# Transformer layer with differential and forgetting attention and product-key experts

A Trainium2 kernel in raw Bass, and a series of changes to it. Each change is traced through the code, then its result is given.

The kernel runs one transformer layer over 512 tokens in four tiles of 128, then a dense evaluation of a product-key expert network over blocks of experts. One Python list, `order`, names the pieces of work, and TensorE, the Scalar engine and the Vector engine each walk it in their own instruction stream. For every tile, keys and routes are chosen, copied to `slot`, and turned into one-hot matrices in a small `onehot` ring; TensorE multiplies these in groups of G4 = 4 tokens into `Y`, the Scalar engine copies the result to one half of `gbuf`, and a DMA issued by GpSimd stores each block of GT = 32 tokens to `gate_map`. PSUM regions `SC`, `TR`, `OV` and `Y` and the spans of `arena` are reused throughout. All ordering between engines and DMAs comes from counted semaphores.

## The inputs

The reference program's inputs, by name, type and shape:

~~~text
x: float32 [1, 512, 1024]
meta_tokens: float32 [16, 1024]
norm_mix_g: float32 [1, 1024]
w_in: float32 [1, 1024, 5128]
b_gate: float32 [1, 2048]
b_forget: float32 [1, 8]
diff_qnorm_g: float32 [1, 64]
diff_knorm_g: float32 [1, 64]
diff_lambda: float32 [1, 4, 64]
diff_subln_g: float32 [1, 128]
fox_qnorm_g: float32 [1, 64]
fox_knorm_g: float32 [1, 64]
w_branch_diff: float32 [1, 512, 1024]
w_branch_fox: float32 [1, 512, 1024]
w_out: float32 [1, 1024, 1024]
norm_ffn_g: float32 [1, 1024]
peer_w_q: float32 [1, 1024, 2048]
peer_subkeys: float32 [1, 8, 2, 128, 128]
peer_u: float32 [1, 16384, 1024]
peer_v: float32 [1, 16384, 1024]
~~~

## The kernel

This version passes the check below. Parts that the changes do not touch are left out, as marked.

~~~python
from contextlib import ExitStack
import concourse.bass as bass
from concourse import mybir
ALU = mybir.AluOpType
ACT = mybir.ActivationFunctionType
AX = mybir.AxisListType
F32 = mybir.dt.float32
F32R = mybir.dt.float32r
BF16 = mybir.dt.bfloat16
U32 = mybir.dt.uint32
P = 128
D = 1024
KD = D // P
SEQ = 512
N_META = 16
NT = SEQ // P
KEYS = SEQ + N_META
CHUNK = 64
EPS = 1e-6
LAMBDA_INIT = 0.2
ROPE_THETA = 10000.0
DH, DV, DPAIRS = 64, 128, 4
N_DIFF, N_FOX = 4, 8
W = 512
DQ, DK, DVO, FQ, FK, FV = (i * W for i in range(6))
FF = 6 * W
GATES = FF + N_FOX
PH, NKEYS, TOPK = 8, 128, 16
SLOTS = PH * TOPK
WSLOTS = 4
WK = 2
GT = 32
GBLK = SEQ // GT
G4 = 4
EB = 4
NB = NKEYS // EB
LOWEST = -3.0e38
MASKED = -1.0e30
C_ID, C_TRI, C_MASKD, C_MASKF, C_W = 0, P, 2 * P, 3 * P, 4 * P
K_MIXG, K_FQG, K_FKG, K_SUB, K_ROW0, K_ROW1, K_LSEL, K_LNEG, K_FFNG = 0, 8, 9, 10, 11, 12, 13, 21, 29
K_W = 37
R_QG, R_KG, R_LAM, R_W = 0, DH, 2 * DH, 6 * DH
def build(nc, x, meta, w_in, b_gate, b_forget, w_bd, w_bf, w_out, w_pq, subkeys_t, u_t, v,
          table, cols, rows, rope, gate_map, out):
    with ExitStack() as ctx:
        def sb(name, shape, dt=F32):
            return ctx.enter_context(nc.sbuf_tensor(name, shape, dt))
        def sem(name):
            return ctx.enter_context(nc.semaphore(name))
        h2T_at, ARENA = 36864, 36864 + KD * SEQ
        arena = sb("arena", [P, ARENA])
        base = nc.sbuf_base - 4 * ARENA
        spans = {}
        def carve(names, at=0):
            for name, n in names:
                spans[name] = arena[:, at:at + n]
                at += n
            assert at <= h2T_at
        def over(name, at, dims, dt=F32):
            return nc.alloc_sbuf_tensor_at(name, [P, *dims], dt, offset=base + 4 * at)[:]
        carve((("kT", 2 * DPAIRS * KEYS), ("V", 2 * (NT + 1) * W), ("hT", KD * KEYS), ("wring", WSLOTS * WK * W),
               ("subk", 2 * PH * NKEYS), ("work", 6144), ("onehot", 2 * G4 * 2 * P), ("gbuf", 2 * NKEYS * GT)))
        kT = spans["kT"].rearrange("p (b j k) -> p b j k", b=2, j=DPAIRS)
        V = spans["V"].rearrange("p (b s w) -> p b s w", b=2, s=NT + 1)
        hT = spans["hT"].rearrange("p (k q) -> p k q", k=KD)
        wring = spans["wring"].rearrange("p (s k w) -> p s k w", s=WSLOTS, k=WK)
        subk = spans["subk"].rearrange("p (n k) -> p n k", n=2 * PH)
        work = spans["work"]
        gbuf = spans["gbuf"].rearrange("p (b e t) -> p b e t", b=2, e=NKEYS)
        onehot = spans["onehot"].rearrange("p (b x c k) -> p b x c k", b=2, x=G4, c=2)
        at = {}
        end = 0
        for name, n in (("u", EB * D), ("u_hi", EB * D), ("h_hi", KD * SEQ), ("w0", EB * SEQ), ("w_hi0", EB * SEQ),
                        ("w1", EB * SEQ), ("w_hi1", EB * SEQ), ("v0", EB * W), ("v_hi0", EB * W), ("v1", EB * W),
                        ("v_hi1", EB * W), ("g0", EB * SEQ), ("g1", EB * SEQ)):
            at[name] = end
            end += n
        assert end <= h2T_at
        u_whole = over("u_whole", at["u"], [EB, KD, P])
# ... lines 80 to 130 left out
        PT = [work[:, 3648 + i * 640:3648 + (i + 1) * 640] for i in range(2)]
# ... lines 132 to 160 left out
        SC = ctx.enter_context(nc.psum_tensor("SC", [P, 4 * W], F32))
        TR = ctx.enter_context(nc.psum_tensor("TR", [P, W], F32))
        OV = ctx.enter_context(nc.psum_tensor("OV", [P, W], F32))
        Y = ctx.enter_context(nc.psum_tensor("Y", [P, D], F32))
        def bank(i):
            return SC[:, i * W:(i + 1) * W]
        def part_bank(o):
            return (TR[:, :], OV[:, :], Y[:, 0:W], Y[:, W:2 * W])[o % 4]
        def meta_T(c):
            b = (c % 2) * 2 * W
            return SC[0:N_META, b + 640:b + 640 + P]
# ... lines 172 to 223 left out
        pqT_psum = sem("pqT_psum")
        pqT_copied = sem("pqT_copied")
        key_scores = sem("key_scores")
        keys_taken = sem("keys_taken")
        gate_shift = sem("gate_shift")
        gate_exp = sem("gate_exp")
        route_ready = sem("route_ready")
        slot_psum = sem("slot_psum")
        slot_ready = sem("slot_ready")
        onehot_ready = sem("onehot_ready")
        gmap_psum = sem("gmap_psum")
        gmap_copied = sem("gmap_copied")
        gmap_stored = [sem(f"gmap_stored{i}") for i in range(2)]
        h_high = sem("h_high")
        h_split = sem("h_split")
        u_landed = [sem(f"u_landed{i}") for i in range(EB)]
        u_high = sem("u_high")
        u_split = sem("u_split")
        v_landed = [sem(f"v_landed{i}") for i in range(2)]
# ... lines 243 to 252 left out
        out_stored = sem("out_stored")
        N_CONST = 10
        KV = [DK, FK, DVO, FV]
        tiles = [(s * P, P) for s in range(NT)] + [(SEQ, N_META)]
        NKT = len(tiles)
        PASSES = [(NT, 0), (1, 2, 3)]
        KV = [DK, FK, DVO, FV]
        front = ([("q", 0), ("q", 1), ("qT", 0), ("qT", 1)] + [("unit", u) for u in range(12)] + [("heads_out", 0)]
                 + [("gate", n) for n in range(4)] + [("yT", 0), ("yT", 1)]
                 + [("branch", n) for n in range(4)] + [("merge", 0), ("out", 0), ("out", 1), ("h2", 0), ("h2T", 0)]
                 + [p for n in range(4) for p in (("pq", n), ("keys", n), ("route", n))])
        cost = {"kv": 20, "kT": 4, "forget": 8, "q": 8, "qT": 3, "unit": 5, "heads_out": 5, "gate": 7, "yT": 2,
                "branch": 4, "merge": 5, "out": 7, "h2": 4, "h2T": 3, "pq": 7, "keys": 9, "route": 8, "dense": 5}
        def kv_pieces(p):
            return [("kv", (p, 0)), ("kT", (p, 0)), ("kv", (p, 1)), ("kT", (p, 1)), ("kv", (p, 2)), ("kv", (p, 3)),
                    ("forget", p)]
        def gates_and_front(t):
            pieces = []
            if t + 1 < NT:
                pieces = (kv_pieces(1) if t == 0 else []) + front
            else:
                pieces = [("dense", j) for j in range(-1, EB)]
            groups = P // G4
            total, done, e, order = sum(cost[k] for k, _ in pieces), 0, 0, [("slots", t, 0)]
            for k, a in pieces:
                done += cost[k]
                order.append((k, t + 1, a))
                e1 = groups * done // total
                if e1 > e:
                    order.append(("gmap", t, (e, e1)))
                    e = e1
            if e < groups:
                order.append(("gmap", t, (e, groups)))
            return order
        order = [(k, 0, a) for k, a in kv_pieces(0) + front]
        for t in range(NT):
            order += gates_and_front(t)
        all_chunks, first_chunk = [], {}
        def add_group(key, w, c0, k_tiles):
            v = w.rearrange("(k p) n -> p k n", p=P)
            first_chunk[key] = len(all_chunks)
            all_chunks.extend(v[:, k:k + WK, c0:c0 + W] for k in range(0, k_tiles, WK))
        for k, t, a in order:
            if k == "kv":
                add_group((k, a), w_in, KV[a[1]], KD)
            elif k == "q":
# ... lines 299 to 307 left out
        def group_done(k_tiles, *key):
            return first_chunk[key] + k_tiles // WK
        def kv_item(p, g, i):
            return (0 if p == 0 else 4 * len(PASSES[0])) + g * len(PASSES[p]) + i
        def kv_bank(p, g, i):
            return kv_item(p, g, i) % 4
# ... lines 314 to 320 left out
        V_ITEMS = [0, 2 * len(PASSES[0])]
# ... lines 322 to 327 left out
        N_LOADS = 13
        CONSTS = 16 * N_LOADS
        N_GROUPS = SEQ // G4
# ... lines 331 to 333 left out
        def _(sp):
            def load_x(i, t):
                c0, r = tiles[t]
                src = x[c0:c0 + r, :] if t < NT else meta
                sp.dma_start(xin[i % 2][0:r, :], src).then_inc(x_in[i % 2], 16)
            def load_chunk(n):
                if n >= WSLOTS:
                    sp.wait_ge(chunk_done, n - WSLOTS + 1)
                sp.dma_start(wring[:, n % WSLOTS, :, :], all_chunks[n]).then_inc(w_in_sem[n % WSLOTS], 16)
# ... lines 343 to 364 left out
            def load_u(b, j):
                if not (isinstance(b, int) and b == 0):
                    sp.wait_ge(pre_ready, b * EB + (j + 1 - EB))
                sp.dma_start(u_whole[:, j, :, :], u_t[b * EB + j]).then_inc(u_landed[j], 16)
            def load_v(b, h):
                if not (isinstance(b, int) and b == 0):
                    sp.wait_ge(part_ready, b * (2 * NT) + (NT * (h + 1) - 2 * NT))
                sp.dma_start(v_whole[h], v_t[b][:, :, h * W:(h + 1) * W]).then_inc(v_landed[h], 16)
            def load_g(b, parity):
                if not (isinstance(b, int) and b < 2):
                    sp.wait_ge(w_gated, b * EB - EB)
                sp.dma_start(gates[parity].rearrange("p b j t -> p b (j t)"), gate_map_t[b]).then_inc(g_landed[parity], 16)
# ... lines 377 to 390 left out
            load_u(1, 1)
            sp.wait_ge(slot_ready, NT)
            load_v(0, 0)
            for i in range(2):
                sp.wait_ge(gmap_stored[i], 16 * (GBLK // 2))
            load_g(0, 0)
            load_g(1, 1)
# ... lines 398 to 411 left out
        def _(pe):
            idm = ident[:, 0:P]
            tri = ident[:, P:2 * P]
            def use_chunks(key, k_tiles, lhs, acc, bias=None):
                if bias is not None:
                    nc.tensor.matmul(acc, *bias, start=True, stop=False)
                for j in range(k_tiles // WK):
                    n = first_chunk[key] + j
                    pe.wait_ge(w_in_sem[n % WSLOTS], 16 * (n // WSLOTS + 1))
                    for i in range(WK):
                        k = j * WK + i
                        mm = nc.tensor.matmul(acc, lhs(k), wring[:, n % WSLOTS, i, :],
                                              start=(k == 0 and bias is None), stop=(k == k_tiles - 1))
                    mm.then_inc(chunk_done, 1)
            def turn(dst, src, r=P):
                for j in range(src.shape[-1] // P):
                    mm = nc.tensor.transpose(dst[:, j * P:j * P + r], src[0:r, j * P:(j + 1) * P], ident[0:r, 0:r])
                return mm
            def headsT(key, r):
                i = head_no[key]
                pe.wait_ge(heads_ready, i + 1)
                if i >= 1:
                    pe.wait_ge(qk_ready, i)
                turn(TR, heads[i % 2], r).then_inc(headsT_ready, 1)
            def kv(t, a):
                p, g = a
                key_tiles = PASSES[p]
                for j in range(KD // WK):
                    n = first_chunk[("kv", a)] + j
                    pe.wait_ge(w_in_sem[n % WSLOTS], 16 * (n // WSLOTS + 1))
                    for i, s in enumerate(key_tiles):
                        c0, r = tiles[s]
                        m = kv_item(p, g, i)
                        first = kv_item(p, 0, 0)
                        if j == 0 and m - 4 >= first:
                            g4, i4 = divmod(m - 4 - first, len(key_tiles))
                            if g4 < 2:
                                pe.wait_ge(heads_ready, head_no[("k", p, g4, i4)] + 1)
                            else:
                                pe.wait_ge(v_copied, V_ITEMS[p] + (g4 - 2) * len(key_tiles) + i4 + 1)
                        for b in range(WK):
                            k = j * WK + b
                            mm = nc.tensor.matmul(bank(m % 4)[0:r, :], hT[:, k, c0:c0 + r],
                                                  wring[:, n % WSLOTS, b, :], start=(k == 0), stop=(k == KD - 1))
                        if i == len(key_tiles) - 1:
                            mm.then_inc(chunk_done, 1)
                        elif j == KD // WK - 1:
                            mm.then_inc(kv_ready, 1)
            def kT_(t, a):
                p, g = a
                for i, s in enumerate(PASSES[p]):
                    headsT(("k", p, g, i), tiles[s][1])
            def forget(t, p):
                pe.wait_ge(qk_ready, head_no[("k", p, 1, len(PASSES[p]) - 1)] + 1)
                for s in PASSES[p]:
# ... lines 467 to 469 left out
                    for k in range(KD):
                        mm = nc.tensor.matmul(o, hT[:, k, c0:c0 + r], wf[:, k, :], start=False, stop=(k == KD - 1))
                mm.then_inc(f_ready, 1)
                pe.wait_ge(logf_ready, p + 1)
                for s in PASSES[p]:
# ... lines 475 to 482 left out
                    mm = nc.tensor.matmul(o, tri, logf[:, s, :], start=False, stop=True)
                mm.then_inc(cum_ready, 1)
                pe.wait_ge(cum_copied, p + 1)
                for i, s in enumerate(PASSES[p]):
                    r = tiles[s][1]
                    mm = nc.tensor.transpose(TR[0:16, i * P:i * P + r], cum2[0:r, s, :], ident[0:r, 0:r])
                mm.then_inc(cumT_ready, 1)
            def q(t, g):
                if g == 0 and t < 2:
                    pe.wait_ge(v_copied, 2 * sum(len(x_) for x_ in PASSES[0:t + 1]))
                use_chunks(("q", t, g), KD, lambda k: hT[:, k, t * P:(t + 1) * P], bank(g))
            def qT_(t, g):
                headsT(("q", t, g), P)
            def scores(t, c):
                n, nk = 16 * t + c, (t + 1) * P
                if c >= 2:
                    pe.wait_ge(exp_ready, n - 1)
                if c >= 9 or (c % 2 == 1 and c >= 3):
                    pe.wait_ge(PTm_copied, 12 * t + (c - 5 if c >= 9 else (c - 1) // 2))
                fox = c >= 2 * N_DIFF
                g = c - 8 if fox else (c % 2) * N_DIFF + c // 2
                lo = DH * (g % 2)
                query = qT[fox][lo:lo + DH, g // 2, :]
                b = (c % 2) * 2 * W
                acc, accm = SC[:, b:b + nk], SC[:, b + nk:b + nk + N_META]
                nc.tensor.matmul(acc, query, kT[lo:lo + DH, int(fox), g // 2, 0:nk], start=True, stop=False)
                if fox:
                    nc.tensor.matmul(acc, decL[g // 4][:, g % 4, :], decR[:, 0:nk], start=False, stop=False)
                nc.tensor.matmul(acc[:, nk - P:nk], ident_bf[:, :], mask_bf[:, int(fox), :], start=False, stop=True)
                mm = nc.tensor.matmul(accm, query, kT[lo:lo + DH, int(fox), g // 2, SEQ:KEYS], start=True,
                                      stop=not fox)
                if fox:
                    mm = nc.tensor.matmul(accm, decL[g // 4][:, g % 4, :], decR[:, SEQ:KEYS], start=False, stop=True)
                mm.then_inc(scores_ready, 1)
            def probsT(t, u):
                c = 2 * u + 1 if u < N_DIFF else u + N_DIFF
# ... lines 519 to 526 left out
                turn(TR, pr[:, 0:nk])
                nc.tensor.transpose(meta_T(c), pr[:, nk:nk + N_META], idm).then_inc(PT_ready, 1)
            def pv(t, u):
                n = 12 * t + u
# ... lines 531 to 539 left out
                for s in range(t + 1):
                    nc.tensor.matmul(o, pt[:, s * P:(s + 1) * P], V[:, int(fox), s, h * wv:(h + 1) * wv],
                                     start=(s == 0), stop=False)
                nc.tensor.matmul(o, pt[0:N_META, SEQ:SEQ + P], V[0:N_META, int(fox), NT, h * wv:(h + 1) * wv],
                                 start=False, stop=True).then_inc(pv_done, 1)
            def unit(t, u):
                if u == 0:
                    pe.wait_ge(qk_ready, head_no[("q", t, 1)] + 1)
                    pe.wait_ge(dec_ready, t + 1 + (2 if t else 1))
                    if t >= 1:
                        pe.wait_ge(keys_taken, 4 * t)
                if u < N_DIFF:
                    scores(t, 2 * u)
                    scores(t, 2 * u + 1)
                    if u >= 1:
                        pv(t, u - 1)
                    probsT(t, u)
                    return
                if u == N_DIFF:
                    scores(t, u + N_DIFF)
# ... lines 560 to 565 left out
            def heads_out(t, _):
                pv(t, 11)
            def gate_(t, n):
                use_chunks(("gate", t, n), KD, lambda k: hT[:, k, t * P:(t + 1) * P], bank(n),
                           (ones[32 * n:32 * n + 1, :], bgate[32 * n:32 * n + 1, :]))
            def yT_(t, b):
# ... lines 572 to 576 left out
                turn(TR, (ya, yb)[b]).then_inc(yT_psum, 1)
            def branch(t, n):
                b = n // 2
                pe.wait_ge(yT_ready, 2 * t + b + 1)
                pe.wait_ge(tanh_ready, 4 * t + n + 1)
                use_chunks(("branch", t, n), 4, lambda k: yT[:, b, k, :], bank(n))
            def merge(t, _):
                pe.wait_ge(merged_ready, 2 * t + 2)
                turn(SC, merged).then_inc(mT_psum, 1)
            def out_(t, n):
                pe.wait_ge(mT_ready, t + 1)
                use_chunks(("out", t, n), KD, lambda k: mT[:, k, :], bank(2 + n))
            def h2T_(t, _):
                pe.wait_ge(h2_ready, t + 1)
                turn(SC, h2).then_inc(h2T_psum, 1)
            def pq_(t, n):
                pe.wait_ge(h2T_ready, t + 1)
                if n >= 2:
                    pe.wait_ge(pq_copied, 4 * t + n - 1)
                use_chunks(("pq", t, n), KD, lambda k: h2T[:, k, t * P:(t + 1) * P], bank(2 + n % 2))
            def keys(t, n):
                m = 4 * t + n
                pe.wait_ge(pq_copied, m + 1)
                turn(TR, pq[:, n % 2, :]).then_inc(pqT_psum, 1)
                pe.wait_ge(pqT_copied, m + 1)
                if m >= 1:
                    pe.wait_ge(keys_taken, m)
                for j in range(4):
                    mm = nc.tensor.matmul(OV[:, j * P:(j + 1) * P], pqT[:, j, :], subk[:, 4 * n + j, :],
                                          start=True, stop=True)
                mm.then_inc(key_scores, 1)
            def slots(t, _):
                pe.wait_ge(route_ready, 4 * t + 4)
                pe.wait_ge(pqT_copied, 4 * t + 4)
                for c, src in enumerate((sel[:, 0, :], sel[:, 1, :], gate[:, :])):
                    mm = nc.tensor.transpose(TR[:, c * P:(c + 1) * P], src, idm)
                mm.then_inc(slot_psum, 1)
            def gmap(t, span):
                for m in range(*span):
                    n = t * (P // G4) + m
                    pe.wait_ge(onehot_ready, n + 1)
                    if n >= 2:
                        pe.wait_ge(gmap_copied, n - 1)
                    for i in range(G4):
                        y0 = (n % 2) * W + i * P
                        mm = nc.tensor.matmul(Y[:, y0:y0 + P], onehot[:, n % 2, i, 1, :], onehot[:, n % 2, i, 0, :],
                                              start=True, stop=True)
                    mm.then_inc(gmap_psum, 1)
            def dense_u(b, j):
                pe.wait_ge(u_split, b * EB + (j + 1))
                if not (isinstance(b, int) and b == 0):
                    pe.wait_ge(act_ready, b * EB + (j + 1 - EB))
                for k in range(KD):
                    nc.tensor.matmul(bank(j), u_hi[:, j, k, :], h_hi[:, k, :], start=(k == 0), stop=False)
                    nc.tensor.matmul(bank(j), u_hi[:, j, k, :], h_lo[:, k, :], start=False, stop=False)
                    mm = nc.tensor.matmul(bank(j), u_lo[:, j, k, :], h_hi[:, k, :], start=False, stop=(k == KD - 1))
                mm.then_inc(pre_ready, 1)
            def dense_v(b, parity, h):
                pe.wait_ge(w_split, b * EB + EB)
                pe.wait_ge(v_split, b * 2 + (h + 1))
                for o in range(NT):
# ... lines 638 to 640 left out
                    for j in range(EB):
# ... lines 642 to 645 left out
                        mm = nc.tensor.matmul(part_bank(o), w_lo[parity][:, j, q], v_hi[h][:, j, :], start=False, stop=(j == EB - 1))
                    mm.then_inc(part_ready, 1)
            def dense_block(b, parity):
                for h in range(2):
                    dense_u(b, 2 * h)
                    dense_u(b, 2 * h + 1)
                    dense_v(b - 1, (parity + 1) % 2, h)
            def dense(t, j):
                if j < 0:
                    pe.wait_ge(h_split, 1)
# ... lines 656 to 669 left out
            for k, t, a in order:
                if k in work_of:
                    work_of[k](t, a)
            pe.wait_ge(gmap_copied, N_GROUPS)
            dense_block(1, 1)
            with pe.Fori(1, NB // 2) as c:
# ... lines 676 to 680 left out
        def _(act):
            steps, roots = [0], [0]
            def after(ins):
                steps[0] += 1
                ins.then_inc(act_step, 1)
                act.wait_ge(act_step, steps[0])
            def squares(dst, src, acc=None):
                nc.scalar.activation(dst, src, ACT.Square, accum_out=acc).then_inc(sq_ready, 1)
            def root(r, n):
                roots[0] += 1
                act.wait_ge(var_ready, roots[0])
                nc.scalar.activation(std[0:r, 0:n], ss[0:r, 0:n], ACT.Sqrt).then_inc(std_ready, 1)
            def copy(dst, src, signal):
                nc.scalar.activation(dst, src, ACT.Copy).then_inc(signal, 1)
# ... lines 695 to 699 left out
            def kv(t, a):
                p, g = a
                for i, s in enumerate(PASSES[p]):
                    r = tiles[s][1]
                    if g < 2 and i >= 2:
                        continue
                    wait_kv(act, p, g, i)
                    src = bank(kv_bank(p, g, i))
                    if g < 2:
                        head_squares(("k", p, g, i), src, r)
                    else:
                        copy(V[0:r, g - 2, s, :], src[0:r, :], v_copied)
# ... lines 712 to 716 left out
            def forget(t, p):
# ... lines 718 to 722 left out
                for s in PASSES[p]:
                    r = tiles[s][1]
                    ins = nc.scalar.activation(cum2[0:r, s, 0:8], cum2[0:r, s, 0:8], ACT.Ln, bias=1.0)
                ins.then_inc(f_soft, 1)
            def q(t, g):
                act.wait_ge(chunk_done, group_done(KD, "q", t, g))
                head_squares(("q", t, g), bank(g), P)
# ... lines 730 to 752 left out
            def heads_out(t, _):
                act.wait_ge(od_copied, t + 1)
                squares(ysq, ya)
                root(P, 4)
            def gate_(t, n):
                act.wait_ge(ya_ready, t + 1)
                act.wait_ge(chunk_done, group_done(KD, "gate", t, n))
                nc.scalar.activation(tg[:, n, :], bank(n), ACT.Tanh, scale=0.5).then_inc(tanh_ready, 1)
            def merge(t, _):
                act.wait_ge(mT_psum, t + 1)
                copy(mT.rearrange("p k q -> p (k q)"), SC[:, 0:D], mT_ready)
# ... lines 764 to 767 left out
            def pq_(t, n):
                act.wait_ge(chunk_done, group_done(KD, "pq", t, n))
                copy(pq[:, n % 2, :], bank(2 + n % 2), pq_copied)
            def keys(t, n):
                m = 4 * t + n
                act.wait_ge(pqT_psum, m + 1)
                if m >= 1:
                    act.wait_ge(key_scores, m)
                copy(pqT.rearrange("p j q -> p (j q)"), TR[:, :], pqT_copied)
            def route(t, n):
                m = 4 * t + n
                act.wait_ge(gate_shift, m + 1)
                g_ = gate[:, n * 2 * TOPK:(n + 1) * 2 * TOPK]
                nc.scalar.activation(g_, g_, ACT.Exp).then_inc(gate_exp, 1)
            def gmap(t, span):
                for m in range(*span):
                    n = t * (P // G4) + m
                    blk, i = divmod(n, GT // G4)
                    act.wait_ge(gmap_psum, n + 1)
                    if i == 0 and blk >= 2:
                        act.wait_ge(gmap_stored[blk % 2], 16 * (blk // 2))
                    copy(gbuf[:, blk % 2, :, i * G4:(i + 1) * G4].rearrange("p e t -> p t e"),
                         Y[:, (n % 2) * W:(n % 2 + 1) * W].rearrange("p (t e) -> p t e", t=G4), gmap_copied)
            def high(dst, src, signal):
                nc.scalar.activation(dst, src, ACT.Copy).then_inc(signal, 1)
            def u_high_(b, j):
                act.wait_ge(u_landed[j], b * 16 + 16)
                high(u_hi[:, j, :, :], u_whole[:, j, :, :], u_high)
            def v_high_(b, h):
                act.wait_ge(v_landed[h], b * 16 + 16)
                high(v_hi[h], v_whole[h], v_high)
            def gelu(b, parity, j):
                act.wait_ge(pre_ready, b * EB + (j + 1))
# ... lines 801 to 803 left out
            def w_high_(b, parity, j):
                act.wait_ge(w_gated, b * EB + (j + 1))
                high(w_hi[parity][:, j, :], w_whole[parity][:, j, :], w_high)
            def dense_block(b, parity, last=False):
                for j in range(EB):
# ... lines 809 to 817 left out
                    else:
                        w_high_(b, parity, j - 1)
            def dense(t, j):
                if j < 0:
                    act.wait_ge(h2T_ready, NT)
                    act.wait_ge(u_landed[0], 16)
                    high(h_hi, h2T[:, :, :], h_high)
# ... lines 825 to 859 left out
        def _(dve):
            steps, sums = [0], [0]
            def after(ins):
                steps[0] += 1
                ins.then_inc(dve_step, 1)
                dve.wait_ge(dve_step, steps[0])
            def wait_squares():
                sums[0] += 1
                dve.wait_ge(sq_ready, sums[0])
# ... lines 869 to 876 left out
            def norm_heads(key, r, psum, which, tile, scale):
# ... lines 878 to 885 left out
                if which is None:
                    nc.vector.tensor_tensor(v3(hd[0:r, :]), v3(psum[0:r, :]), rb, ALU.mult).then_inc(heads_ready, 1)
                    return
                after(nc.vector.tensor_tensor(v3(qraw[0:r, :]), v3(psum[0:r, :]), rb, ALU.mult))
                C = ropeC[0:r, which, tile, :].unsqueeze(1).to_broadcast([r, 8, DH])
                S = ropeS[0:r, which, tile, :]
                nc.vector.tensor_tensor(v3(hd[0:r, :]), v3(qraw[0:r, :]), C, ALU.mult)
                H = DH // 2
# ... lines 894 to 898 left out
            def put_T(key, dst, r, gain):
# ... lines 900 to 903 left out
                else:
                    nc.vector.tensor_scalar(dst, src, gain, None, ALU.mult).then_inc(qk_ready, 1)
            def kv(t, a):
                p, g = a
                if g < 2:
                    for i, s in enumerate(PASSES[p]):
                        if i >= 2:
                            continue
                        norm_heads(("k", p, g, i), tiles[s][1], bank(kv_bank(p, g, i)), 1 if g == 0 else None, s, None)
# ... lines 913 to 950 left out
            def q(t, g):
                norm_heads(("q", t, g), P, bank(g), 0 if g == 0 else None, t, DH ** -0.5)
            def qT_(t, g):
                put_T(("q", t, g), qT[g], P, None if g == 0 else small[:, K_FQG:K_FQG + 1])
                if g == 1:
                    dve.wait_ge(dec_ready, t + (2 if t else 1))
                    for h in range(N_FOX):
                        ins = nc.vector.tensor_scalar(decL[h // 4][:, h % 4, :], cumT[:, t * P:(t + 1) * P],
                                                      small[0:16, K_LSEL + h:K_LSEL + h + 1],
                                                      small[0:16, K_LNEG + h:K_LNEG + h + 1], ALU.mult, ALU.add)
                    ins.then_inc(dec_ready, 1)
# ... lines 962 to 966 left out
            def unit(t, u):
                width = (t + 1) * P + N_META
                if u < N_DIFF:
# ... lines 970 to 978 left out
                    nc.vector.scalar_tensor_tensor(out=p1, in0=p1, scalar=rsum[:, c + 1:c + 2], in1=p0,
                                                   op0=ALU.mult, op1=ALU.add).then_inc(mix_ready, 1)
                else:
                    if u == N_DIFF:
# ... lines 983 to 994 left out
            def heads_out(t, _):
                after(nc.vector.reciprocal(rsum[:, 8:16], psum_p[:, 8:16]))
                dve.wait_ge(pv_done, 12 * (t + 1))
                nc.vector.tensor_tensor(v3(yb), v3(OV[:, :]), rsum[:, 8:16].unsqueeze(2).to_broadcast([P, 8, DH]),
                                        ALU.mult).then_inc(yb_ready, 1)
                wait_squares()
                after(nc.vector.tensor_reduce(ss[:, 0:4], ysq.rearrange("p (h d) -> p h d", h=4), AX.X, ALU.add))
                inverse_root(P, 4, DV)
                y3 = ya.rearrange("p (h d) -> p h d", h=4)
                nc.vector.tensor_tensor(y3, y3, rstd[:, 0:4].unsqueeze(2).to_broadcast([P, 4, DV]),
                                        ALU.mult).then_inc(ya_ready, 1)
            def yT_(t, b):
                dve.wait_ge(yT_psum, 2 * t + b + 1)
                dst = yT[:, b, :, :].rearrange("p k q -> p (k q)")
                if b == 0:
                    nc.vector.tensor_scalar(dst, TR[:, :], small[:, K_SUB:K_SUB + 1], 1.0 - LAMBDA_INIT,
                                            ALU.mult, ALU.mult).then_inc(yT_ready, 1)
                else:
                    nc.vector.tensor_copy(dst, TR[:, :]).then_inc(yT_ready, 1)
            def merge(t, _):
                for n in range(2):
                    dve.wait_ge(chunk_done, group_done(4, "branch", t, 2 + n))
                    nc.vector.scalar_tensor_tensor(out=tg[:, n, :], in0=tg[:, n, :], scalar=1.0, in1=bank(n),
                                                   op0=ALU.add, op1=ALU.mult)
# ... lines 1019 to 1029 left out
            def h2_(t, _):
                wait_squares()
                inverse_root(P, 1, D)
                nc.vector.tensor_scalar(h2, hs[:, t, :], rstd[:, 0:1], None, ALU.mult).then_inc(h2_ready, 1)
            def h2T_(t, _):
                dve.wait_ge(h2T_psum, t + 1)
                nc.vector.tensor_tensor(h2T[:, :, t * P:(t + 1) * P], SC[:, 0:D].rearrange("p (k q) -> p k q", k=KD),
                                        small[:, K_FFNG:K_FFNG + KD].unsqueeze(2).to_broadcast([P, KD, P]),
                                        ALU.mult).then_inc(h2T_ready, 1)
            def top16(vals, inds, src, n, signal=None, value=None):
                after(nc.vector.max(vals[:, 0:8], src))
                nc.vector.max_index(inds[:, 0:8], vals[:, 0:8], src)
                ins = nc.vector.match_replace(scrap[:, 0:n], vals[:, 0:8], src, LOWEST)
                if signal is not None:
                    ins.then_inc(signal, 1)
                    dve.wait_ge(signal, value)
                else:
                    after(ins)
                after(nc.vector.max(vals[:, 8:16], scrap[:, 0:n]))
                after(nc.vector.max_index(inds[:, 8:16], vals[:, 8:16], scrap[:, 0:n]))
            def keys(t, n):
                m = 4 * t + n
                dve.wait_ge(key_scores, m + 1)
                for j in range(4):
                    top16(top[:, 4 * n + j, :], topi[:, 4 * n + j, :], OV[:, j * P:(j + 1) * P], NKEYS,
                          keys_taken if j == 3 else None, m + 1)
            def route(t, n):
                m = 4 * t + n
                hh = slice(2 * n, 2 * n + 2)
# ... lines 1059 to 1074 left out
                if m == 0:
                    dve.wait_ge(iota_ready, 2)
                for c in range(2):
                    for h in range(2):
# ... lines 1079 to 1088 left out
                    after(nc.vector.tensor_reduce(sel[:, c, e0:e0 + 2 * TOPK],
                                                  hot.rearrange("p h k a -> p (h k) a"), AX.X, ALU.add))
                dve.wait_ge(gate_exp, m + 1)
                after(nc.vector.tensor_reduce(gsum[:, 0, hh], g2, AX.X, ALU.add))
                after(nc.vector.reciprocal(gsum[:, 1, hh], gsum[:, 0, hh]))
                nc.vector.tensor_tensor(g2, g2, gsum[:, 1, hh].unsqueeze(2).to_broadcast([P, 2, TOPK]),
                                        ALU.mult).then_inc(route_ready, 1)
            def slots(t, _):
                dve.wait_ge(slot_psum, t + 1)
                nc.vector.tensor_copy(slot[:, :, :].rearrange("p c q -> p (c q)"), TR[:, 0:3 * P]).then_inc(slot_ready, 1)
                dve.wait_ge(slot_ready, t + 1)
            def gmap(t, span):
                for m in range(*span):
                    n = t * (P // G4) + m
                    if n >= 2:
                        dve.wait_ge(gmap_psum, n - 1)
                    for i in range(G4):
                        q_ = m * G4 + i
                        nc.vector.tensor_scalar(onehot[:, n % 2, i, 0, :], iota128[:, :], slot[:, 0, q_:q_ + 1],
                                                slot[:, 2, q_:q_ + 1], ALU.is_equal, ALU.mult)
                        ins = nc.vector.tensor_scalar(onehot[:, n % 2, i, 1, :], iota128[:, :], slot[:, 1, q_:q_ + 1],
                                                      None, ALU.is_equal)
                    ins.then_inc(onehot_ready, 1)
            def low(lo, whole, hi, signal):
                nc.vector.tensor_tensor(lo, whole, hi.bitcast(F32), ALU.subtract).then_inc(signal, 1)
            def u_low(b, j):
                dve.wait_ge(u_high, b * EB + (j + 1))
                low(u_lo[:, j, :, :], u_whole[:, j, :, :], u_hi[:, j, :, :], u_split)
            def v_low(b, h):
                dve.wait_ge(v_high, b * 2 + (h + 1))
                low(v_lo[h], v_whole[h], v_hi[h], v_split)
            def times_gate(b, parity, j, g_loads):
# ... lines 1121 to 1123 left out
                w3 = w_whole[parity][:, j, :].rearrange("p (b t) -> p b t", b=GBLK)
                nc.vector.tensor_tensor(w3, w3, gates[parity][:, :, j, :], ALU.mult).then_inc(w_gated, 1)
            def w_low(b, parity, j):
                dve.wait_ge(w_high, b * EB + (j + 1))
                low(w_lo[parity][:, j, :], w_whole[parity][:, j, :], w_hi[parity][:, j, :], w_split)
# ... lines 1129 to 1135 left out
            def dense_block(b, parity, g_loads, last=False):
                for j in range(EB):
# ... lines 1138 to 1148 left out
                    if j % 2:
                        add_parts(b - 1, j // 2)
            def dense(t, j):
                if j < 0:
                    dve.wait_ge(h_high, 1)
                    dve.wait_ge(chunk_done, group_done(KD, "pq", NT - 1, 3))
                    low(h_lo, h2T, h_hi, h_split)
                    u_low(0, 0)
# ... lines 1157 to 1169 left out
            H = DH // 2
            for which, g in ((1, kg), (0, qg)):
                def gb(lo, hi):
                    return g[:, lo:hi].unsqueeze(1).to_broadcast([P, NKT, hi - lo])
# ... lines 1174 to 1186 left out
            def put_hT(i):
# ... lines 1188 to 1190 left out
                nc.vector.tensor_tensor(hT[:, :, c0:c0 + r], src,
                                        small[:, K_MIXG:K_MIXG + KD].unsqueeze(2).to_broadcast([P, KD, r]),
                                        ALU.mult).then_inc(hT_ready, 1)
            for i, s in enumerate(token_order):
                r = tiles[s][1]
# ... lines 1196 to 1199 left out
                nc.vector.tensor_scalar(xn[i % 2][0:r, :], xin[i % 2][0:r, :], rstd[0:r, 0:1], None,
                                        ALU.mult).then_inc(xn_ready, 1)
                if i >= 1:
                    put_hT(i - 1)
# ... lines 1204 to 1221 left out
            for h in range(2):
                v_low(NB - 1, h)
                add_parts(NB - 1, h)
        @block.gpsimd
        def _(pool):
            nc.gpsimd.iota(iota16[:, :], pattern=[[1, TOPK]], base=0, channel_multiplier=0,
                           allow_small_or_imprecise_dtypes=True).then_inc(iota_ready, 1)
            nc.gpsimd.iota(iota128[:, :], pattern=[[1, NKEYS]], base=0, channel_multiplier=0,
                           allow_small_or_imprecise_dtypes=True).then_inc(iota_ready, 1)
            for blk in range(GBLK):
                pool.wait_ge(gmap_copied, (blk + 1) * (GT // G4))
                pool.dma_start(gate_map[blk], gbuf[:, blk % 2, :, :]).then_inc(gmap_stored[blk % 2], 16)
def kernel(**inputs):
    import numpy as np
    import concourse.bacc as bacc
    from concourse.bass_utils import run_bass_kernel_spmd
    nc = bacc.Bacc("TRN2", target_bir_lowering=False, num_devices=1)
    def flat(name):
        return np.ascontiguousarray(np.asarray(inputs[name])[0])
    tri = (np.arange(P)[:, None] <= np.arange(P)[None, :]).astype(np.float32)
    col = np.arange(P)[None, :]
    row = np.arange(P)[:, None]
    mask_f = np.where(col <= row, 0.0, MASKED)
    mask_d = np.where(col // CHUNK <= row // CHUNK, 0.0, MASKED)
    table = np.concatenate([np.eye(P), tri, mask_d, mask_f], axis=1).astype(np.float32)
    pos = np.concatenate([np.arange(SEQ) + N_META, np.arange(N_META), np.zeros(P - N_META)]).astype(np.float32)
    inv = np.float32(ROPE_THETA) ** (-np.arange(0, DH, 2, dtype=np.float32) / np.float32(DH))
    ang = pos[:, None] * inv[None, :].astype(np.float32)
    cos, sin = np.cos(ang), np.sin(ang)
    rope = np.concatenate([cos, cos, -sin, sin], axis=1).astype(np.float32)
    rope = np.ascontiguousarray(rope.reshape(NT + 1, P, 2 * DH).transpose(1, 0, 2))
    r = np.arange(P)
    lower = ((r >= 8) & (r < 16)).astype(np.float32)
    head = np.arange(N_FOX)[None, :]
    lsel = (r[:, None] == head).astype(np.float32)
    lneg = -(r[:, None] - 8 == head).astype(np.float32)
    two = lambda a: np.concatenate([a, a])[:, None]
    cols = np.concatenate([flat("norm_mix_g").reshape(KD, P).T, two(flat("fox_qnorm_g")), two(flat("fox_knorm_g")),
                           flat("diff_subln_g")[:, None], lower[:, None], 1.0 - lower[:, None], lsel, lneg,
                           flat("norm_ffn_g").reshape(KD, P).T], axis=1).astype(np.float32)
    rows = np.concatenate([flat("diff_qnorm_g"), flat("diff_knorm_g"),
                           flat("diff_lambda").reshape(-1)])
    arrays = {
        "x": np.ascontiguousarray(np.asarray(inputs["x"])[0]),
        "meta": np.ascontiguousarray(inputs["meta_tokens"]),
        "w_in": flat("w_in"), "b_gate": np.ascontiguousarray(inputs["b_gate"]),
        "b_forget": np.ascontiguousarray(inputs["b_forget"]),
        "w_bd": flat("w_branch_diff"), "w_bf": flat("w_branch_fox"), "w_out": flat("w_out"),
        "w_pq": flat("peer_w_q"),
        "subkeys_t": np.ascontiguousarray(flat("peer_subkeys").transpose(3, 0, 1, 2).reshape(P, 2 * PH, NKEYS)),
        "u_t": np.ascontiguousarray(flat("peer_u").reshape(NKEYS, NKEYS, KD, P).transpose(0, 3, 2, 1)),
        "v": flat("peer_v"),
        "table": table, "cols": cols, "rows": np.tile(rows[None, :], (P, 1)), "rope": rope,
    }
    aps = {n: nc.dram_tensor(n, a.shape, mybir.dt.from_np(a.dtype), kind="ExternalInput").ap()
           for n, a in arrays.items()}
    aps["gate_map"] = nc.dram_tensor("gate_map", (GBLK, P, NKEYS, GT), F32, kind="Internal").ap()
    out = nc.dram_tensor("out", (SEQ, D), F32, kind="ExternalOutput").ap()
    build(nc, **aps, out=out)
    res = run_bass_kernel_spmd(nc, [arrays], core_ids=[0])
    return res.results[0]["out"].reshape(1, SEQ, D)
~~~

## The check

Each version is built for the chip and then run in the instruction-level simulator with its race detector on. The run must end, and the outputs must be finite and agree with the reference within bounds. A version can fail by a data race (a PSUM bank conflict among them), a semaphore race, a deadlock, NaN or inf, wrong values, a read of memory that it has not written, or a refusal by the build. The simulator fills memory that was never written with NaN and refuses most reads of bytes that still belong to an earlier tile.

## Change 1, to the kernel above

~~~diff
--- before.py
+++ after.py
@@ -32,6 +32,8 @@
 GT = 32
 GBLK = SEQ // GT
 G4 = 4
+HOTS = 4
+AHEAD = 2
 EB = 4
 NB = NKEYS // EB
 LOWEST = -3.0e38
@@ -47,7 +49,7 @@
             return ctx.enter_context(nc.sbuf_tensor(name, shape, dt))
         def sem(name):
             return ctx.enter_context(nc.semaphore(name))
-        h2T_at, ARENA = 36864, 36864 + KD * SEQ
+        h2T_at, ARENA = 38144, 38144 + KD * SEQ
         arena = sb("arena", [P, ARENA])
         base = nc.sbuf_base - 4 * ARENA
         spans = {}
@@ -59,7 +61,7 @@
         def over(name, at, dims, dt=F32):
             return nc.alloc_sbuf_tensor_at(name, [P, *dims], dt, offset=base + 4 * at)[:]
         carve((("kT", 2 * DPAIRS * KEYS), ("V", 2 * (NT + 1) * W), ("hT", KD * KEYS), ("wring", WSLOTS * WK * W),
-               ("subk", 2 * PH * NKEYS), ("work", 6144), ("onehot", 2 * G4 * 2 * P), ("gbuf", 2 * NKEYS * GT)))
+               ("subk", 2 * PH * NKEYS), ("work", 6144), ("onehot", HOTS * G4 * 2 * P), ("gbuf", 2 * NKEYS * GT)))
         kT = spans["kT"].rearrange("p (b j k) -> p b j k", b=2, j=DPAIRS)
         V = spans["V"].rearrange("p (b s w) -> p b s w", b=2, s=NT + 1)
         hT = spans["hT"].rearrange("p (k q) -> p k q", k=KD)
@@ -67,7 +69,7 @@
         subk = spans["subk"].rearrange("p (n k) -> p n k", n=2 * PH)
         work = spans["work"]
         gbuf = spans["gbuf"].rearrange("p (b e t) -> p b e t", b=2, e=NKEYS)
-        onehot = spans["onehot"].rearrange("p (b x c k) -> p b x c k", b=2, x=G4, c=2)
+        onehot = spans["onehot"].rearrange("p (b x c k) -> p b x c k", b=HOTS, x=G4, c=2)
         at = {}
         end = 0
         for name, n in (("u", EB * D), ("u_hi", EB * D), ("h_hi", KD * SEQ), ("w0", EB * SEQ), ("w_hi0", EB * SEQ),
@@ -230,7 +232,8 @@
         route_ready = sem("route_ready")
         slot_psum = sem("slot_psum")
         slot_ready = sem("slot_ready")
-        onehot_ready = sem("onehot_ready")
+        hot1_ready = sem("hot1_ready")
+        hot2_ready = sem("hot2_ready")
         gmap_psum = sem("gmap_psum")
         gmap_copied = sem("gmap_copied")
         gmap_stored = [sem(f"gmap_stored{i}") for i in range(2)]
@@ -614,7 +617,8 @@
             def gmap(t, span):
                 for m in range(*span):
                     n = t * (P // G4) + m
-                    pe.wait_ge(onehot_ready, n + 1)
+                    pe.wait_ge(hot2_ready, n + 1)
+                    pe.wait_ge(hot1_ready, n + 1)
                     if n >= 2:
                         pe.wait_ge(gmap_copied, n - 1)
                     for i in range(G4):
@@ -788,6 +792,9 @@
                         act.wait_ge(gmap_stored[blk % 2], 16 * (blk // 2))
                     copy(gbuf[:, blk % 2, :, i * G4:(i + 1) * G4].rearrange("p e t -> p t e"),
                          Y[:, (n % 2) * W:(n % 2 + 1) * W].rearrange("p (t e) -> p t e", t=G4), gmap_copied)
+                    if i == GT // G4 - 1:
+                        act.wait_ge(gmap_copied, n + 1)
+                        act.dma_start(gate_map[blk], gbuf[:, blk % 2, :, :]).then_inc(gmap_stored[blk % 2], 16)
             def high(dst, src, signal):
                 nc.scalar.activation(dst, src, ACT.Copy).then_inc(signal, 1)
             def u_high_(b, j):
@@ -1095,20 +1102,22 @@
                                         ALU.mult).then_inc(route_ready, 1)
             def slots(t, _):
                 dve.wait_ge(slot_psum, t + 1)
+                if t:
+                    dve.wait_ge(hot2_ready, t * (P // G4))
                 nc.vector.tensor_copy(slot[:, :, :].rearrange("p c q -> p (c q)"), TR[:, 0:3 * P]).then_inc(slot_ready, 1)
                 dve.wait_ge(slot_ready, t + 1)
             def gmap(t, span):
-                for m in range(*span):
+                m0, m1 = (m + AHEAD if m else 0 for m in span)
+                for m in range(m0, min(m1, P // G4)):
                     n = t * (P // G4) + m
-                    if n >= 2:
-                        dve.wait_ge(gmap_psum, n - 1)
+                    if n >= HOTS:
+                        dve.wait_ge(gmap_psum, n - HOTS + 1)
                     for i in range(G4):
                         q_ = m * G4 + i
-                        nc.vector.tensor_scalar(onehot[:, n % 2, i, 0, :], iota128[:, :], slot[:, 0, q_:q_ + 1],
-                                                slot[:, 2, q_:q_ + 1], ALU.is_equal, ALU.mult)
-                        ins = nc.vector.tensor_scalar(onehot[:, n % 2, i, 1, :], iota128[:, :], slot[:, 1, q_:q_ + 1],
-                                                      None, ALU.is_equal)
-                    ins.then_inc(onehot_ready, 1)
+                        ins = nc.vector.tensor_scalar(onehot[:, n % HOTS, i, 0, :], iota128[:, :],
+                                                      slot[:, 0, q_:q_ + 1], slot[:, 2, q_:q_ + 1],
+                                                      ALU.is_equal, ALU.mult)
+                    ins.then_inc(hot1_ready, 1)
             def low(lo, whole, hi, signal):
                 nc.vector.tensor_tensor(lo, whole, hi.bitcast(F32), ALU.subtract).then_inc(signal, 1)
             def u_low(b, j):
@@ -1228,9 +1237,18 @@
                            allow_small_or_imprecise_dtypes=True).then_inc(iota_ready, 1)
             nc.gpsimd.iota(iota128[:, :], pattern=[[1, NKEYS]], base=0, channel_multiplier=0,
                            allow_small_or_imprecise_dtypes=True).then_inc(iota_ready, 1)
-            for blk in range(GBLK):
-                pool.wait_ge(gmap_copied, (blk + 1) * (GT // G4))
-                pool.dma_start(gate_map[blk], gbuf[:, blk % 2, :, :]).then_inc(gmap_stored[blk % 2], 16)
+            pool.wait_ge(iota_ready, 2)
+            for t in range(NT):
+                pool.wait_ge(slot_ready, t + 1)
+                for m in range(P // G4):
+                    n = t * (P // G4) + m
+                    if n >= HOTS:
+                        pool.wait_ge(gmap_psum, n - HOTS + 1)
+                    for i in range(G4):
+                        q_ = m * G4 + i
+                        ins = nc.gpsimd.tensor_scalar(onehot[:, n % HOTS, i, 1, :], iota128[:, :],
+                                                      slot[:, 1, q_:q_ + 1], None, ALU.is_equal)
+                    ins.then_inc(hot2_ready, 1)
 def kernel(**inputs):
     import numpy as np
     import concourse.bacc as bacc
~~~

The change deepens the onehot ring to HOTS slots, gives GpSimd the half built from slot[:, 1], lets the Vector engine build ahead by AHEAD groups, and moves the gate_map stores to the Scalar engine's queue. Two things are to be checked: whether slots overwrites slot only after GpSimd's last read of it, and whether gmap's matmuls read the onehot slot that both builders filled for group n.

GpSimd reads `slot[:, 1, q_:q_ + 1]` four times a group and increments `hot2_ready` on the fourth, so tile t-1's last group brings the count to 32t. For t >= 1 `slots` waits `hot2_ready, t * (P // G4)`, the same 32t, before its `tensor_copy`. The Trainium skill's GPSIMD page states that an instruction completes only when all eight cores are done, and a core finishes its share of one instruction before it starts the next. The overwrite follows the last read.

Both builders fill `onehot[:, n % HOTS, ...]` with HOTS = 4, while the matmuls read `onehot[:, n % 2, i, 1, :]` and `onehot[:, n % 2, i, 0, :]`. Group 2 is built in slot 2, yet its matmuls read slot 0 once both hot counts are 3 and `gmap_copied` is 1. Group 4 also builds in slot 0, and its wait is `gmap_psum` >= 1, the end of group 0's matmuls.

Nothing therefore orders GpSimd's write for group 4 against TensorE's read for group 2: a data race on slot 0. The matmuls of `gmap` never read slots 2 and 3, so values would be wrong too, but outputs are compared only after the run.

Verdict: it fails with a data race.

Result: the version failed with a data race.

~~~text
RaceCondition: Single-core race (core 0)
READ(arena) without proper synchronization with prior op WRITE(arena) which is Pool instruction #24, but this READ is only synchronized with Pool instructions through #19.
Prior Instruction I-9765 :  PL TensorScalarPtr wait:S[gmap_psum]>=1 out=[dt.float32@arena_set+25984:[[42240, 128], [1, 128]]] in=[dt.float32@iota128_set:[[128, 128], [1, 128]], dt.float32@slot_set+144:[[384, 128], [1, 1]]] op0=AluOpType.is_equal reverse0=False op1=AluOpType.bypass reverse1=False apply_transpose=False is_tensor_scalar_addr=False is_scalar_tensor_tensor=False is_tensor_tensor_scan=False negate_second_output=False 
[cut]
~~~

## Change 2, to the kernel above

~~~diff
--- before.py
+++ after.py
@@ -436,6 +436,8 @@
             def kv(t, a):
                 p, g = a
                 key_tiles = PASSES[p]
+                if (p, g) == (1, 0):
+                    pe.wait_ge(h2T_ready, 1)
                 for j in range(KD // WK):
                     n = first_chunk[("kv", a)] + j
                     pe.wait_ge(w_in_sem[n % WSLOTS], 16 * (n // WSLOTS + 1))
@@ -490,6 +492,8 @@
             def q(t, g):
                 if g == 0 and t < 2:
                     pe.wait_ge(v_copied, 2 * sum(len(x_) for x_ in PASSES[0:t + 1]))
+                if g == 0 and t >= 2:
+                    pe.wait_ge(h2T_ready, t)
                 use_chunks(("q", t, g), KD, lambda k: hT[:, k, t * P:(t + 1) * P], bank(g))
             def qT_(t, g):
                 headsT(("q", t, g), P)
@@ -546,8 +550,6 @@
                 if u == 0:
                     pe.wait_ge(qk_ready, head_no[("q", t, 1)] + 1)
                     pe.wait_ge(dec_ready, t + 1 + (2 if t else 1))
-                    if t >= 1:
-                        pe.wait_ge(keys_taken, 4 * t)
                 if u < N_DIFF:
                     scores(t, 2 * u)
                     scores(t, 2 * u + 1)
~~~

The change removes TensorE's wait on keys_taken at the start of unit and adds waits on h2T_ready before the second kv pass and before q from the third tile on. Two things are to be checked: whether the Vector engine's reads of OV in keys have ended before pv of the next tile writes OV, and whether each awaited h2T_ready count comes from work placed earlier in order.

In `keys` the Vector engine reads `OV` in `max`, `max_index` and `match_replace`; later steps read `scrap`. The last `match_replace`, for j == 3, increments `keys_taken`, and `top16` then waits on that count itself, m + 1. Only afterwards does the Vector engine go on to `route`, whose final `tensor_tensor` increments `route_ready`. On TensorE, `slots` of tile t waits `route_ready, 4 * t + 4`, and `gates_and_front(t)` puts `("slots", t, 0)` ahead of every piece of tile t+1. A `route_ready` of 4t + 4 implies a `keys_taken` of 4t + 4, which is the count `unit` of tile t+1 used to await. All of `pv` for that tile follows `slots` in TensorE's stream, so the reads have ended.

`h2T_` increments `h2T_ready` once per tile. The second kv pass waits for 1, and tile 0's whole `front` precedes `gates_and_front(0)`, where that pass stands. `q` of tile t >= 2 waits for t, and tile t-1's `h2T` stands one `front` earlier. TensorE's own `pq_` of tile t-1 already waited for `h2T_ready` t, so each added wait is met on arrival.

Verdict: it passes the check.

Result: the version passed the check.

## Change 3, to the kernel above

~~~diff
--- before.py
+++ after.py
@@ -788,6 +788,9 @@
                         act.wait_ge(gmap_stored[blk % 2], 16 * (blk // 2))
                     copy(gbuf[:, blk % 2, :, i * G4:(i + 1) * G4].rearrange("p e t -> p t e"),
                          Y[:, (n % 2) * W:(n % 2 + 1) * W].rearrange("p (t e) -> p t e", t=G4), gmap_copied)
+                    if i == GT // G4 - 1:
+                        act.wait_ge(gmap_copied, n + 1)
+                        act.dma_start(gate_map[blk], gbuf[:, blk % 2, :, :]).then_inc(gmap_stored[blk % 2], 16)
             def high(dst, src, signal):
                 nc.scalar.activation(dst, src, ACT.Copy).then_inc(signal, 1)
             def u_high_(b, j):
~~~

The change makes the Scalar engine, after its last copy into a gbuf block, wait on gmap_copied and issue a DMA of that block to gate_map that increments gmap_stored. Two things are to be checked: whether the DMA starts only after all of the block's copies have landed, and whether the awaited gmap_stored counts imply that every DMA reading that half of gbuf has ended.

A block takes GT // G4 = 8 groups, and the Scalar engine's copy of group n raises `gmap_copied` to n + 1. The added `act.wait_ge(gmap_copied, n + 1)` runs at i == 7, so block 0's DMA waits for 8 copies. All of that block's copies have landed before it starts.

The GpSimd loop is still there: it waits `gmap_copied, (blk + 1) * (GT // G4)`, also 8 for block 0, and issues its own DMA of the same `gbuf` half to `gate_map[blk]`. Each block now has two stores, on the Scalar and GpSimd queues, released by the same count, and neither waits for the other's increment of `gmap_stored`. The Trainium skill's DMA page says that such transfers interleave on the same 16 engines and that only a completion semaphore orders them. The two writes of `gate_map[0]` race.

A second fault comes later. Each block adds 32 to `gmap_stored`, but reuse at block 2 awaits 16, which one store can supply while the other still reads `gbuf`. The `gate_map[0]` conflict is met first, since it needs only block 0. In that first overlap both stores write equal bytes; the reuse of `gbuf` would let the late store read bytes of a later block.

Verdict: it fails with a data race.

Result: the version failed with a data race.

~~~text
RaceCondition: Single-core race (core 0)
WRITE(gate_map) without proper synchronization with prior op WRITE(gate_map) that updates gmap_stored0 to 16, but this WRITE only waited on gmap_stored0 >= 0. Both are SDMA packets (numbered per (queue, engine) ring, over the whole run, in the order their producers registered them): prior is packets on HWDGE queue of Activation (qActDynamicHW) engines 0,1,2,3,4,5,6,7,8,9,10,11,12,13,14,15 (#0 on engine 0); current is packets on SWDGE queue 0 (qPoolDynamic) engines 0,1,2,3,4,5,6,7,8,9,10,11,12,13,14,15 (#0 on engine 0): different DMA queues, and nothing but a waited semaphore orders packets acr [cut]
[cut]
~~~
